# Removal of the STOP debugging switch from the five engine programs and from the weight-piece helpers of the two-block kernel

A Trainium2 kernel in raw Bass, reviewed for correctness before it was run.

## The reference

~~~python
import math
import jax, jax.numpy as jnp
from jax import lax
import numpy as np
D_MODEL = 2048
BATCH = 1
SEQ = 256
DEPTH = 1
MIX_WIDTH = D_MODEL
DIFF_WIDTH = MIX_WIDTH // 2
MLA_WIDTH = MIX_WIDTH - DIFF_WIDTH
DH_DIFF = 64
DV_DIFF = 2 * DH_DIFF
H_DIFF = DIFF_WIDTH // DV_DIFF
QK_NOPE = 128
QK_ROPE = 64
QK_HEAD = QK_NOPE + QK_ROPE
V_MLA = 128
H_MLA = MLA_WIDTH // V_MLA
Q_LORA = 512
KV_LORA = 256
ROPE_THETA = 10000.0
D_FF = ((8 * D_MODEL + 3 * 256 - 1) // (3 * 256)) * 256
REL_BUCKETS = 32
REL_MAX_DIST = 128
Q_BLOCK = 128
EPS = 1e-6
Q_DIFF_COLS = H_DIFF * 2 * DH_DIFF
K_DIFF_COLS = H_DIFF * 2 * DH_DIFF
V_DIFF_COLS = H_DIFF * DV_DIFF
IN_COLS = Q_DIFF_COLS + K_DIFF_COLS + V_DIFF_COLS + Q_LORA + KV_LORA + QK_ROPE
def rms_norm(x, g):
    xf = x.astype(jnp.float32)
    y = xf * lax.rsqrt(jnp.mean(xf * xf, axis=-1, keepdims=True) + EPS)
    return (y * g.astype(jnp.float32)).astype(x.dtype)
def t5_bucket(rel):
    nb = REL_BUCKETS // 2
    max_exact = nb // 2
    base = jnp.where(rel > 0, nb, 0)
    n = jnp.abs(rel)
    nf = jnp.maximum(n, 1).astype(jnp.float32)
    large = max_exact + (jnp.log(nf / max_exact) / math.log(REL_MAX_DIST / max_exact)
                         * (nb - max_exact)).astype(jnp.int32)
    large = jnp.minimum(large, nb - 1)
    return base + jnp.where(n < max_exact, n, large)
def rope_tables(seq):
    pos = jnp.arange(seq, dtype=jnp.float32)
    inv = 1.0 / (ROPE_THETA ** (jnp.arange(0, QK_ROPE, 2, dtype=jnp.float32) / QK_ROPE))
    ang = pos[:, None] * inv[None, :]
    return jnp.cos(ang)[:, None, :], jnp.sin(ang)[:, None, :]
def rope_tail(x, cos, sin):
    nope, pe = x[..., :QK_NOPE], x[..., QK_NOPE:]
    half = QK_ROPE // 2
    x1, x2 = pe[..., :half], pe[..., half:]
    c, s = cos.astype(x.dtype), sin.astype(x.dtype)
    return jnp.concatenate([nope, x1 * c - x2 * s, x2 * c + x1 * s], axis=-1)
def to_blocks(t):
    b, s = t.shape[:2]
    return jnp.moveaxis(t.reshape(b, s // Q_BLOCK, Q_BLOCK, *t.shape[2:]), 1, 0)
def from_blocks(t):
    t = jnp.moveaxis(t, 0, 1)
    return t.reshape(t.shape[0], t.shape[1] * t.shape[2], *t.shape[3:])
def differential_attention(q, k, v, lam, rel_bias):
    s = q.shape[1]
    scale = DH_DIFF ** -0.5
    k_pos = jnp.arange(s, dtype=jnp.int32)
    lam32 = lam.astype(jnp.float32)
    def block(args):
        q_blk, i = args
        logits = jnp.einsum('bqhcd,bkhcd->bchqk', q_blk, k).astype(jnp.float32) * scale
        q_pos = i * Q_BLOCK + jnp.arange(Q_BLOCK, dtype=jnp.int32)
        bias = rel_bias[t5_bucket(k_pos[None, :] - q_pos[:, None])]
        logits = logits + jnp.transpose(bias, (2, 0, 1)).astype(jnp.float32)
        p = jax.nn.softmax(logits, axis=-1)
        a = (p[:, 0] - lam32 * p[:, 1]).astype(v.dtype)
        return jnp.einsum('bhqk,bkhe->bqhe', a, v)
    out = lax.map(block, (to_blocks(q), jnp.arange(s // Q_BLOCK, dtype=jnp.int32)))
    return from_blocks(out)
def latent_attention(q, k, v):
    scale = QK_HEAD ** -0.5
    def block(q_blk):
        logits = jnp.einsum('bqhd,bkhd->bhqk', q_blk, k).astype(jnp.float32) * scale
        p = jax.nn.softmax(logits, axis=-1).astype(v.dtype)
        return jnp.einsum('bhqk,bkhd->bqhd', p, v)
    return from_blocks(lax.map(block, to_blocks(q)))
def first_inputs(seed: int = 0) -> dict:
    key = jax.random.key(seed)
    ks = jax.random.split(key, 24)
    f32 = jnp.float32
    L = DEPTH
    def w(k, shape, fan_in, scale=1.0):
        return jax.random.normal(k, shape, f32) * (scale * fan_in ** -0.5)
    def gain(k, shape):
        return 1.0 + 0.02 * jax.random.normal(k, shape, f32)
    return {
        "x": jax.random.normal(ks[0], (BATCH, SEQ, D_MODEL), f32),
        "c": jax.random.normal(ks[1], (BATCH, D_MODEL), f32),
        "rel_bias": 0.5 * jax.random.normal(ks[2], (REL_BUCKETS, H_DIFF), f32),
        "w_ada": w(ks[3], (L, D_MODEL, 6 * D_MODEL), D_MODEL, 0.5),
        "b_ada": 0.1 * jax.random.normal(ks[4], (L, 6 * D_MODEL), f32),
        "g_norm1": gain(ks[5], (L, D_MODEL)),
        "w_in": w(ks[6], (L, D_MODEL, IN_COLS), D_MODEL),
        "g_q_diff": gain(ks[7], (L, DH_DIFF)),
        "g_k_diff": gain(ks[8], (L, DH_DIFF)),
        "lambda_vecs": 0.1 * jax.random.normal(ks[9], (L, 4, DH_DIFF), f32),
        "g_subln": gain(ks[10], (L, DV_DIFF)),
        "g_q_a": gain(ks[11], (L, Q_LORA)),
        "w_q_b": w(ks[12], (L, Q_LORA, H_MLA * QK_HEAD), Q_LORA),
        "g_kv_a": gain(ks[13], (L, KV_LORA)),
        "w_kv_b": w(ks[14], (L, KV_LORA, H_MLA * (QK_NOPE + V_MLA)), KV_LORA),
        "g_q_mla": gain(ks[15], (L, QK_HEAD)),
        "g_k_mla": gain(ks[16], (L, QK_HEAD)),
        "w_out": w(ks[17], (L, MIX_WIDTH, D_MODEL), MIX_WIDTH),
        "g_norm2": gain(ks[18], (L, D_MODEL)),
        "w_gate": w(ks[19], (L, D_MODEL, D_FF), D_MODEL),
        "w_up": w(ks[20], (L, D_MODEL, D_FF), D_MODEL),
        "w_down": w(ks[21], (L, D_FF, D_MODEL), D_FF),
    }
def first_block(x, c, rel_bias, w_ada, b_ada, g_norm1, w_in, g_q_diff, g_k_diff, lambda_vecs,
              g_subln, g_q_a, w_q_b, g_kv_a, w_kv_b, g_q_mla, g_k_mla, w_out,
              g_norm2, w_gate, w_up, w_down):
    b, s, _ = x.shape
    cos, sin = rope_tables(s)
    c_act = jax.nn.silu(c)
    for l in range(DEPTH):
        lambda_init = 0.8 - 0.6 * math.exp(-0.3 * l)
        mod = c_act @ w_ada[l] + b_ada[l]
        sh1, sc1, gt1, sh2, sc2, gt2 = [m[:, None, :] for m in jnp.split(mod, 6, axis=-1)]
        h = rms_norm(x, g_norm1[l]) * (1 + sc1) + sh1
        proj = h @ w_in[l]
        o = 0
        q_d = proj[..., o:o + Q_DIFF_COLS].reshape(b, s, H_DIFF, 2, DH_DIFF); o += Q_DIFF_COLS
        k_d = proj[..., o:o + K_DIFF_COLS].reshape(b, s, H_DIFF, 2, DH_DIFF); o += K_DIFF_COLS
        v_d = proj[..., o:o + V_DIFF_COLS].reshape(b, s, H_DIFF, DV_DIFF); o += V_DIFF_COLS
        cq = proj[..., o:o + Q_LORA]; o += Q_LORA
        ckv = proj[..., o:o + KV_LORA]; o += KV_LORA
        k_pe = proj[..., o:o + QK_ROPE]
        lv = lambda_vecs[l]
        lam = (jnp.exp(jnp.sum(lv[0] * lv[1])) - jnp.exp(jnp.sum(lv[2] * lv[3]))
               + lambda_init)
        q_d = rms_norm(q_d, g_q_diff[l])
        k_d = rms_norm(k_d, g_k_diff[l])
        a_out = differential_attention(q_d, k_d, v_d, lam, rel_bias)
        a_out = (rms_norm(a_out, g_subln[l]) * (1.0 - lambda_init)).reshape(b, s, DIFF_WIDTH)
        q_m = (rms_norm(cq, g_q_a[l]) @ w_q_b[l]).reshape(b, s, H_MLA, QK_HEAD)
        kv = (rms_norm(ckv, g_kv_a[l]) @ w_kv_b[l]).reshape(b, s, H_MLA, QK_NOPE + V_MLA)
        k_nope, v_m = kv[..., :QK_NOPE], kv[..., QK_NOPE:]
        k_m = jnp.concatenate(
            [k_nope, jnp.broadcast_to(k_pe[:, :, None, :], (b, s, H_MLA, QK_ROPE))], axis=-1)
        q_m = rope_tail(rms_norm(q_m, g_q_mla[l]), cos, sin)
        k_m = rope_tail(rms_norm(k_m, g_k_mla[l]), cos, sin)
        b_out = latent_attention(q_m, k_m, v_m).reshape(b, s, MLA_WIDTH)
        mix = jnp.concatenate([a_out, b_out], axis=-1) @ w_out[l]
        x = x + gt1 * mix
        h2 = rms_norm(x, g_norm2[l]) * (1 + sc2) + sh2
        ffn = (jax.nn.silu(h2 @ w_gate[l]) * (h2 @ w_up[l])) @ w_down[l]
        x = x + gt2 * ffn
    return x
MIX_WIDTH_2 = D_MODEL
GROUP_WIDTH = MIX_WIDTH_2 // 4
HEAD_DIM = 128
N_HEADS_PER_MIXER = GROUP_WIDTH // HEAD_DIM
CHUNK = 128
SHORT_CONV = 3
CONFORMER_CONV = 31
POOL_WINDOWS = (2, 4, 8, 16)
POOL_GROUP = GROUP_WIDTH // len(POOL_WINDOWS)
D_FF_2 = ((8 * D_MODEL // 3 + 255) // 256) * 256
PLE_DIM = 256
A_COLS = 2 * GROUP_WIDTH
B_COLS = 3 * GROUP_WIDTH
C_COLS = 2 * GROUP_WIDTH
D_COLS = GROUP_WIDTH
IN_COLS_2 = A_COLS + B_COLS + C_COLS + D_COLS
def _rms(x, g):
    xf = x.astype(jnp.float32)
    y = xf * lax.rsqrt(jnp.mean(xf * xf, axis=-1, keepdims=True) + EPS)
    return (y * g.astype(jnp.float32)).astype(x.dtype)
def _ln(x, g, b):
    xf = x.astype(jnp.float32)
    mu = jnp.mean(xf, axis=-1, keepdims=True)
    xc = xf - mu
    var = jnp.mean(xc * xc, axis=-1, keepdims=True)
    y = xc * lax.rsqrt(var + EPS) * g.astype(jnp.float32) + b.astype(jnp.float32)
    return y.astype(x.dtype)
def _causal_dwconv(x, w):
    k, c = w.shape
    return lax.conv_general_dilated(
        x, w[:, None, :].astype(x.dtype), window_strides=(1,), padding=[(k - 1, 0)],
        dimension_numbers=("NWC", "WIO", "NWC"), feature_group_count=c)
def _mixer_sgu(z, ln_g, ln_b, w_s, b_s):
    bsz, s, _ = z.shape
    n = s // CHUNK
    z = jax.nn.gelu(z)
    u, v = jnp.split(z, 2, axis=-1)
    v = _ln(v.reshape(bsz, s, N_HEADS_PER_MIXER, HEAD_DIM), ln_g, ln_b)
    v = v.reshape(bsz, n, CHUNK, N_HEADS_PER_MIXER, HEAD_DIM)
    mask = jnp.tril(jnp.ones((CHUNK, CHUNK), dtype=bool))
    wm = jnp.where(mask[None], w_s, jnp.zeros((), w_s.dtype))
    sp = jnp.einsum("hts,bnshd->bnthd", wm, v) + b_s.T[:, :, None]
    out = u.reshape(bsz, n, CHUNK, N_HEADS_PER_MIXER, HEAD_DIM) * sp
    return out.reshape(bsz, s, GROUP_WIDTH)
def _mixer_shortconv(z, conv_w):
    h, bg, cg = jnp.split(z, 3, axis=-1)
    return bg * _causal_dwconv(cg * h, conv_w)
def _mixer_conformer(z, conv_w, conv_b, ln_g, ln_b):
    a, g = jnp.split(z, 2, axis=-1)
    h = a * jax.nn.sigmoid(g)
    h = _causal_dwconv(h, conv_w) + conv_b
    h = _ln(h, ln_g, ln_b)
    return jax.nn.silu(h)
def _mixer_pool(z, pool_w, pool_scale):
    bsz, s, _ = z.shape
    zg = z.reshape(bsz, s, len(POOL_WINDOWS), POOL_GROUP)
    cs = jnp.cumsum(zg.astype(jnp.float32), axis=1)
    pos = jnp.arange(1, s + 1, dtype=jnp.int32)
    pooled = []
    for gi, w in enumerate(POOL_WINDOWS):
        c = cs[:, :, gi]
        lagged = jnp.pad(c, ((0, 0), (w, 0), (0, 0)))[:, :s]
        count = jnp.minimum(pos, w).astype(jnp.float32)
        pooled.append((c - lagged) / count[None, :, None])
    pooled = jnp.stack(pooled, axis=2).astype(z.dtype) - zg
    out = jnp.einsum("bsgc,gcd->bsgd", pooled, pool_w).reshape(bsz, s, GROUP_WIDTH)
    return out * pool_scale
def second_inputs(seed: int = 0) -> dict:
    key = jax.random.key(seed)
    ks = jax.random.split(key, 24)
    f = jnp.float32
    L, D, G, H, hd = DEPTH, D_MODEL, GROUP_WIDTH, N_HEADS_PER_MIXER, HEAD_DIM
    nrm = lambda k, shape, scale: jax.random.normal(k, shape, f) * scale
    gain = lambda k, shape: 1.0 + 0.05 * jax.random.normal(k, shape, f)
    return {
        "x": jax.random.normal(ks[0], (BATCH, SEQ, D), f),
        "p": jax.random.normal(ks[1], (DEPTH, BATCH, SEQ, PLE_DIM), f),
        "norm_mix_g": gain(ks[2], (L, D)),
        "w_in": nrm(ks[3], (L, D, IN_COLS_2), D ** -0.5),
        "sgu_ln_g": gain(ks[4], (L, H, hd)),
        "sgu_ln_b": nrm(ks[5], (L, H, hd), 0.02),
        "sgu_w": nrm(ks[6], (L, H, CHUNK, CHUNK), CHUNK ** -0.5),
        "sgu_b": gain(ks[7], (L, H, CHUNK)),
        "sc_conv_w": nrm(ks[8], (L, SHORT_CONV, G), SHORT_CONV ** -0.5),
        "cf_conv_w": nrm(ks[9], (L, CONFORMER_CONV, G), CONFORMER_CONV ** -0.5),
        "cf_conv_b": nrm(ks[10], (L, G), 0.02),
        "cf_ln_g": gain(ks[11], (L, G)),
        "cf_ln_b": nrm(ks[12], (L, G), 0.02),
        "pool_w": nrm(ks[13], (L, len(POOL_WINDOWS), POOL_GROUP, POOL_GROUP), POOL_GROUP ** -0.5),
        "pool_scale": 0.5 + 0.1 * jax.random.normal(ks[14], (L, G), f),
        "w_out": nrm(ks[15], (L, MIX_WIDTH_2, D), MIX_WIDTH_2 ** -0.5),
        "norm_ffn_g": gain(ks[16], (L, D)),
        "w_gate": nrm(ks[17], (L, D, D_FF_2), D ** -0.5),
        "w_up": nrm(ks[18], (L, D, D_FF_2), D ** -0.5),
        "w_down": nrm(ks[19], (L, D_FF_2, D), D_FF_2 ** -0.5),
        "norm_ple_g": gain(ks[20], (L, D)),
        "w_ple_gate": nrm(ks[21], (L, D, D), D ** -0.5),
        "w_ple_proj": nrm(ks[22], (L, PLE_DIM, D), PLE_DIM ** -0.5),
        "final_norm_g": gain(ks[23], (D,)),
    }
def second_block(x, p, norm_mix_g, w_in, sgu_ln_g, sgu_ln_b, sgu_w, sgu_b, sc_conv_w,
              cf_conv_w, cf_conv_b, cf_ln_g, cf_ln_b, pool_w, pool_scale, w_out,
              norm_ffn_g, w_gate, w_up, w_down, norm_ple_g, w_ple_gate, w_ple_proj,
              final_norm_g):
    h = x
    split_at = [A_COLS, A_COLS + B_COLS, A_COLS + B_COLS + C_COLS]
    for i in range(DEPTH):
        y = _rms(h, norm_mix_g[i])
        z = y @ w_in[i]
        za, zb, zc, zd = jnp.split(z, split_at, axis=-1)
        oa = _mixer_sgu(za, sgu_ln_g[i], sgu_ln_b[i], sgu_w[i], sgu_b[i])
        ob = _mixer_shortconv(zb, sc_conv_w[i])
        oc = _mixer_conformer(zc, cf_conv_w[i], cf_conv_b[i], cf_ln_g[i], cf_ln_b[i])
        od = _mixer_pool(zd, pool_w[i], pool_scale[i])
        h = h + jnp.concatenate([oa, ob, oc, od], axis=-1) @ w_out[i]
        y = _rms(h, norm_ffn_g[i])
        h = h + (jax.nn.silu(y @ w_gate[i]) * (y @ w_up[i])) @ w_down[i]
        y = _rms(h, norm_ple_g[i])
        h = h + jax.nn.sigmoid(y @ w_ple_gate[i]) * (p[i] @ w_ple_proj[i])
    return _rms(h, final_norm_g)
def setup_inputs(seed=0):
    out = dict(first_inputs(seed))
    for name, value in second_inputs(seed + 1).items():
        if name != "x":
            out[name + "_2"] = value
    return out
def reference(
    x, c, rel_bias, w_ada, b_ada, g_norm1, w_in, g_q_diff, g_k_diff, lambda_vecs, g_subln,
    g_q_a, w_q_b, g_kv_a, w_kv_b, g_q_mla, g_k_mla, w_out, g_norm2, w_gate, w_up, w_down, p_2,
    norm_mix_g_2, w_in_2, sgu_ln_g_2, sgu_ln_b_2, sgu_w_2, sgu_b_2, sc_conv_w_2, cf_conv_w_2,
    cf_conv_b_2, cf_ln_g_2, cf_ln_b_2, pool_w_2, pool_scale_2, w_out_2, norm_ffn_g_2, w_gate_2,
    w_up_2, w_down_2, norm_ple_g_2, w_ple_gate_2, w_ple_proj_2, final_norm_g_2,
):
    x = first_block(
        x, c, rel_bias, w_ada, b_ada, g_norm1, w_in, g_q_diff, g_k_diff, lambda_vecs, g_subln,
        g_q_a, w_q_b, g_kv_a, w_kv_b, g_q_mla, g_k_mla, w_out, g_norm2, w_gate, w_up, w_down,
    )
    return second_block(
        x, p_2, norm_mix_g_2, w_in_2, sgu_ln_g_2, sgu_ln_b_2, sgu_w_2, sgu_b_2, sc_conv_w_2,
        cf_conv_w_2, cf_conv_b_2, cf_ln_g_2, cf_ln_b_2, pool_w_2, pool_scale_2, w_out_2,
        norm_ffn_g_2, w_gate_2, w_up_2, w_down_2, norm_ple_g_2, w_ple_gate_2, w_ple_proj_2,
        final_norm_g_2,
    )
_drawn_inputs = setup_inputs
def setup_inputs(seed=0):
    import zlib
    import numpy as np
    out = dict(_drawn_inputs(seed))
    spreads = {}
    factors = {'g_norm1': 8.0,
     'g_q_diff': 8.0,
     'g_k_diff': 8.0,
     'lambda_vecs': 8.0,
     'g_subln': 24.021,
     'g_q_a': 8.0,
     'g_kv_a': 8.0,
     'g_q_mla': 8.0,
     'g_k_mla': 8.0,
     'g_norm2': 7.48,
     'sgu_ln_g_2': 49.6,
     'sgu_ln_b_2': 200.0,
     'sgu_b_2': 37.192,
     'cf_conv_b_2': 86.373,
     'cf_ln_g_2': 200.0,
     'cf_ln_b_2': 200.0,
     'norm_ple_g_2': 200.0,
     'norm_mix_g_2': 5.242,
     'pool_w_2': 3.689,
     'pool_scale_2': 8.0,
     'norm_ffn_g_2': 8.0,
     'p_2': 8.0,
     'w_ple_gate_2': 8.0,
     'w_ple_proj_2': 8.0}
    for name, (base, spread) in spreads.items():
        noise = np.random.default_rng([zlib.crc32(name.encode()), seed]).standard_normal(out[name].shape)
        drawn = base * np.exp(spread * noise) if base else spread * noise
        out[name] = __import__('jax').numpy.asarray(drawn.astype(out[name].dtype))
    for name, factor in factors.items():
        out[name] = (out[name] * factor).astype(out[name].dtype)
    return out
~~~

## The kernel before

This version passed the check below.

Parts that the change does not touch are left out, as marked.

~~~python
import math
from contextlib import ExitStack
import concourse.bass as bass
import numpy as np
from concourse import mybir
F32 = mybir.dt.float32
F32R = mybir.dt.float32r
I32 = mybir.dt.int32
ALU = mybir.AluOpType
ACT = mybir.ActivationFunctionType
AX = mybir.AxisListType
P = 128
S = 256
TT = S // P
D = 2048
KT = D // P
NW = 512
PK = 2
UP = KT // PK
DFF = 5632
FFN_STEPS = DFF // NW
RAW, SPLIT, ADA = 4, 2, 4
HEADS = 8
DH = 64
NOPE, ROPE, QK = 128, 64, 192
VW = 128
LAMBDA_INIT = 0.8 - 0.6 * math.exp(-0.3 * 0)
EPS = 1e-6
REL_BUCKETS, REL_MAX_DIST = 32, 128
GELU_C = math.sqrt(2.0 / math.pi)
CONF_TAPS, SHORT_TAPS = 31, 3
POOL_WINDOWS = (2, 4, 8, 16)
# ... lines 33 to 63 left out
FIRST, PIECES = stages()
IN1_ORDER = (6, 7)
IN2_ORDER = (5, 6, 0, 1, 2, 3, 4, 7)
def build(nc, io):
    with ExitStack() as ctx:
        def sem(name):
            return ctx.enter_context(nc.semaphore(name))
# ... lines 71 to 162 left out
        ps = ctx.enter_context(nc.psum_tensor("ps", [P, 8, NW], F32))
        rel_dram = nc.dram_tensor("rel_dram", (HEADS, P, 2 * S), F32, kind="Internal").ap()
# ... lines 165 to 202 left out
        ada_view = io["w_ada"].rearrange("(k p) n -> p k n", p=P)
        def sp_block2(sp, piece):
            def units(name, view, order):
                for n, u in enumerate(order):
                    for j in range(UP):
                        p = FIRST[name] + n * UP + j
                        if name == "in2" and (n, j) == (0, RAW):
                            sp.wait_ge(x_ready, 2)
                            for dst, key in ((sgu_g, "sgu_ln_g_2"), (sgu_b, "sgu_ln_b_2")):
                                sp.dma_start(dst[:, :], bass.AP(io[key].tensor, 0, [[0, P], [1, NW]])).then_inc(block2_landed, 16)
                            sp.dma_start(sgu_rows[:, :, :], io["sgu_w_2"].rearrange("h t s -> t h s")).then_inc(block2_landed, 16)
                            sp.dma_start(pool_w[:, :, :], io["pool_w_2"].rearrange("g c d -> c g d")).then_inc(block2_landed, 16)
                            sp.dma_start(pool_m[:, :, :, :], io["pool_m"].rearrange("(t p) w s -> p t w s", p=P)).then_inc(block2_landed, 16)
                        piece(p, p % RAW, view, j, slice(u * NW, u * NW + NW))
            units("in2", w2_view["w_in_2"], IN2_ORDER)
            units("out2", w2_view["w_out_2"], range(4))
            def before_ffn2():
                sp.wait_ge(x_ready, 3)
                sp.dma_start(p_rows[:, :, :], io["p_2"].rearrange("b (t p) c -> p (b t) c", p=P)
                             if len(io["p_2"].shape) == 3 else io["p_2"].rearrange("(t p) c -> p t c", p=P)).then_inc(p_landed, 16)
                sp.dma_start(final_g[:, :], bass.AP(io["final_norm_g_2"].tensor, 0, [[0, P], [1, D]])).then_inc(final_landed, 16)
            sp_ffn(sp, piece, "ffn2", w2_view["w_gate_2"], w2_view["w_up_2"], w2_view["w_down_2"], before_ffn2)
            for u in range(4):
# ... lines 226 to 229 left out
            for t in range(TT):
                sp.wait_ge(last_ready, t + 1)
                sp.dma_start(out[:, t, :], result[:, t, :]).then_inc(out_landed, 16)
            sp.wait_ge(out_landed, TT * 16)
        def sp_ffn(sp, piece, name, g_view, u_view, d_view, between=None):
            f = FIRST[name]
            for m in range(2 * UP):
                if m == RAW and between:
                    between()
                elif m == RAW:
                    sp.wait_ge(unit_read, N_OUT1)
                    sp.dma_start(gate[:, :], bass.AP(io["b_ada"].tensor, 5 * D, [[0, P], [1, D]])).then_inc(gate_landed, 16)
                piece(f + m, (f + m) % RAW, (g_view, u_view)[m // UP], m % UP, slice(0, NW))
            with sp.Fori(0, FFN_STEPS - 1) as i:
# ... lines 244 to 259 left out
        def _(sp):
            def piece(p, slot, view, j, cols, width=NW):
                if not isinstance(p, int) or p >= RAW:
                    sp.wait_ge(lo_ready, p - RAW + 1)
                k0 = j * PK
                sp.dma_start(raw[:, slot, :, 0:width], view[:, k0:k0 + PK, cols]).then_inc(raw_landed[slot], 16)
            def ada(n, slot, kt, first):
                if not isinstance(n, int) or n >= ADA:
                    sp.wait_ge(ada_used, n - ADA + 1)
                cols = slice(first + slot * 1024, first + slot * 1024 + 1024)
                src = ada_view[:, kt, cols] if isinstance(kt, int) else ada_view[:, bass.ds(kt, 1), cols].rearrange("p o n -> p (o n)")
                sp.dma_start(ada_raw[:, slot, :], src).then_inc(ada_landed[slot], 16)
            sp.dma_start(x[:, :, :], io["x"].rearrange("b (t p) d -> p (b t) d", p=P)).then_inc(x_landed, 16)
            sp.dma_start(gate[:, :], bass.AP(io["b_ada"].tensor, 2 * D, [[0, P], [1, D]])).then_inc(gate_landed, 16)
            for q in range(4):
                ada(q, q, 0, 0)
# ... lines 276 to 279 left out
            for n, u in enumerate(IN1_ORDER):
                width = NW if u == 6 else 832 - NW
                for j in range(UP):
                    piece(n * UP + j, j % RAW, v, j, slice(u * NW, u * NW + width), width)
                    m = n * UP + j
                    ada(64 + m, m % ADA, m // ADA, 2 * D)
            with sp.Fori(0, 3) as i:
                for m in range(2 * UP):
                    piece(i * 16 + 16 + m, m % RAW, v, m % UP, bass.ds(i * (2 * NW) + (m // UP) * NW, NW))
                    ada(i * 16 + 80 + m, m % ADA, i * 4 + 4 + m // ADA, 2 * D)
            p = FIRST["q_b"]
            for u in range(3):
                for j in range(2):
                    piece(p, p % RAW, w_view["w_q_b"], j, slice(u * NW, u * NW + NW))
                    p += 1
            for u in range(4):
                piece(p, p % RAW, w_view["w_kv_b"], 0, slice(u * NW, u * NW + NW))
                p += 1
            for m in range(RAW):
                piece(FIRST["out1"] + m, (FIRST["out1"] + m) % RAW, w_view["w_out"], m, slice(0, NW))
            sp.wait_ge(rel_stored, 16)
            for h in range(HEADS):
                if h >= 2:
                    sp.wait_ge(bias_used, h - 1)
                for t in range(TT):
                    src = bass.AP(rel_dram.tensor, h * P * 2 * S + S - 1 - t * P, [[2 * S - 1, P], [1, S]])
                    sp.dma_start(bias[:, h % 2, t, :], src).then_inc(bias_landed[h % 2], 16)
                for m in range(8):
                    n = 8 * h + m
                    ada(128 + n, n % ADA, n // ADA, 4 * D)
            for m in range(RAW, 2 * UP):
                p = FIRST["out1"] + m
                piece(p, p % RAW, w_view["w_out"], m % UP, slice(m // UP * NW, m // UP * NW + NW))
            for m in range(2 * UP, 4 * UP):
                p = FIRST["out1"] + m
                piece(p, p % RAW, w_view["w_out"], m % UP, slice(m // UP * NW, m // UP * NW + NW))
            sp_ffn(sp, piece, "ffn1", w_view["w_gate"], w_view["w_up"], w_view["w_down"])
            if STOP == 1:
                sp.wait_ge(x_ready, 2)
                sp.dma_start(io["out"].rearrange("b (t p) d -> p (b t) d", p=P), x[:, :, :]).then_inc(out_landed, 16)
                sp.wait_ge(out_landed, 16)
            else:
                sp_block2(sp, piece)
        def act_block2(env, operand_hi, sum_squares, scale_x):
            act, split, splits, split_body = env
            f = FIRST["in2"]
            act.wait_ge(x_ready, 2)
            sum_squares(3)
            scale_x(3)
            operand_hi(fm_hi, 8, AUX["in2"])
            def part_split(k, g):
                act.wait_ge(part_ready, k + 1)
                act.activation(mix_hi[:, 4 * g:4 * g + 4, :].rearrange("p k t -> p (k t)"),
                               part[:, k % 2, :, :].rearrange("p k t -> p (k t)"), ACT.Copy).then_inc(part_hi, 1)
            splits(f + 2, f + 18)
            act.wait_ge(unit_read, N_OUT1 + 2)
            act.activation(work[:, 0, :].rearrange("p (t n) -> p t n", t=TT), z[:, :, 3072:3584], ACT.Tanh,
                           scale=0.5).then_inc(conf_tanh, 1)
            splits(f + 18, f + 58)
            for t in range(TT):
                act.wait_ge(gelu_in, t + 1)
                act.activation(work[:, t, :], work[:, t, :], ACT.Tanh, scale=GELU_C).then_inc(gelu_tanh, 1)
            splits(f + 58, f + 62)
            act.wait_ge(conf_y, 1)
            act.activation(part[:, 1, :, :], conv[:, :, :], ACT.Tanh, scale=0.5).then_inc(conf_silu, 1)
            splits(f + 62, f + 66)
            for k, g in enumerate(MIX_ORDER):
                part_split(k, g)
            splits(f + 66, FIRST["ffn2"] + 2)
            act.wait_ge(x_ready, 3)
            sum_squares(4)
            scale_x(4)
            operand_hi(fm_hi, 8, AUX["ffn2"])
            operand_hi(p_hi, 1, AUX["p"])
            act_ffn(env, "ffn2", FFN_STEPS)
            act.wait_ge(x_ready, 4)
            sum_squares(5)
            scale_x(5)
            splits(FIRST["ple_p"] + 2, FIRST["ple_g"] + 2)
            operand_hi(fm_hi, 8, AUX["ple"])
            g = FIRST["ple_g"]
            for u in range(4):
                splits(g + UP * u + 2, g + UP * (u + 1) + 2)
                act.wait_ge(pieces_used, g + UP * (u + 1))
                if u >= 2:
                    act.wait_ge(x_ready, 4 + u - 1)
                act.activation(emb_t[:, u % 2, :, :], ps[:, 2 * ((35 + u) % 2):2 * ((35 + u) % 2) + 2, :], ACT.Tanh, scale=0.5)\
                   .then_inc(emb_tanh, 1)
            act.wait_ge(x_ready, 8)
            sum_squares(6)
        def act_ffn(env, name, done):
            act, split, splits, split_body = env
            f = FIRST[name]
            def gate_tanh(j, used):
                act.wait_ge(pieces_used, used)
                act.activation(silu_t[:, :, :], ps[:, 0:2, :], ACT.Tanh, scale=0.5).then_inc(tanh_done, 1)
            def hidden_hi(n):
                act.wait_ge(hidden_turned, n)
                act.activation(hid_hi[:, :, :].rearrange("p k t -> p (k t)"), ps[:, 2:4, :].rearrange("p b t -> p (b t)"), ACT.Copy)\
                   .then_inc(hid_hi_ready, 1)
            splits(f + 2, f + 10)
            gate_tanh(0, f + 8)
            splits(f + 10, f + 18)
            with act.Fori(0, FFN_STEPS - 1) as i:
                hidden_hi(i + done + 1)
                split_body(i, f + 18, 24, range(8))
                gate_tanh(i, i * 24 + f + 24)
                split_body(i, f + 18, 24, range(8, 24))
            hidden_hi(done + FFN_STEPS)
            splits(f + 18 + 24 * (FFN_STEPS - 1), f + 26 + 24 * (FFN_STEPS - 1))
        @block.scalar
        def _(act):
            counts = {"stage": 0}
            def split(p, slot4, slot2, rounds, width=NW):
                act.wait_ge(raw_landed[slot4], rounds)
                if not isinstance(p, int) or p >= SPLIT:
                    act.wait_ge(pieces_used, p - SPLIT + 1)
                act.activation(w_hi[:, slot2, :, 0:width], raw[:, slot4, :, 0:width], ACT.Copy).then_inc(hi_ready, 1)
            def splits(a, b, width=NW):
                for p in range(a, min(b, 370 if STOP == 1 else PIECES)):
                    split(p, p % RAW, p % SPLIT, 16 * (p // RAW + 1), width)
            def split_loop(a, n, body):
                with act.Fori(0, n) as i:
                    split_body(i, a, body, range(body))
            def split_body(i, a, body, which):
                for m in which:
                    p = a + m
                    split(i * body + p, p % RAW, p % SPLIT, i * (16 * body // RAW) + 16 * (p // RAW + 1))
            def operand_hi(dst, banks, first_bank):
                for k in range(banks):
                    b = counts["stage"]
                    act.wait_ge(aux_drained, first_bank + k + 1)
                    act.activation(dst[:, 2 * k:2 * k + 2, :].rearrange("p k t -> p (k t)"), stage[:, b % 4, :], ACT.Copy)\
                       .then_inc(stage_hi, 1)
                    counts["stage"] += 1
            def sum_squares(n):
                act.activation(y[:, 0, :], x[:, 0, :], ACT.Square, accum_out=ssq[:, 0:1]).then_inc(sumsq_act, 1)
            def scale_x(n):
                act.wait_ge(rstd_ready, n)
                for q in range(4):
                    act.activation(y[:, 0, q * NW:(q + 1) * NW], x[:, 0, q * NW:(q + 1) * NW], ACT.Copy,
                                   scale=rstd[:, 0:1]).then_inc(y_scaled, 1)
            act_ffn_env = (act, split, splits, split_body)
            def rows(dst, r0, n, name, off=0):
                act.dma_start(dst[r0:r0 + n, :], bass.AP(io[name].tensor, off, [[P, n], [1, P]])).then_inc(small_landed, 16)
            for name, r0, off in (("c", 0, 0), ("g_norm1", 16, 0), ("b_ada", 32, 0), ("b_ada", 48, D),
                                  ("g_norm2", 64, 0), ("b_ada", 80, 3 * D), ("b_ada", 96, 4 * D), ("norm_mix_g_2", 112, 0)):
# ... lines 427 to 432 left out
            for name, r in (("g_q_diff", 71), ("g_k_diff", 72)):
                act.dma_start(rows_b[r:r + 1, :].rearrange("o (c d) -> o c d", c=2),
                              bass.AP(io[name].tensor, 0, [[0, 1], [0, 2], [1, DH]])).then_inc(small_landed, 16)
            rows(rows_c, 0, 4 * CONF_TAPS, "cf_conv_w_2")
            act.dma_start(onehot[:, :], io["rel_onehot"]).then_inc(small_landed, 16)
            act.dma_start(rel[:, :], io["rel_bias"]).then_inc(small_landed, 16)
            act.dma_start(lam_rows[:, :, :], bass.AP(io["lambda_vecs"].tensor, 0, [[0, P], [DH, 4], [1, DH]])).then_inc(small_landed, 16)
            for dst, name in ((gq_rope, "g_q_mla"), (gk_rope, "g_k_mla")):
                act.dma_start(dst[:, :], bass.AP(io[name].tensor, NOPE, [[0, P], [1, ROPE]])).then_inc(small_landed, 16)
            act.dma_start(cs[:, :, :], io["rope"].rearrange("(t p) c -> p t c", p=P)).then_inc(small_landed, 16)
            act.wait_ge(x_landed, 16)
            sum_squares(1)
            scale_x(1)
            act.wait_ge(c_ready, 1)
            act.activation(c_tanh[:, :], col_a[:, 0:KT], ACT.Tanh, scale=0.5).then_inc(c_tanh_ready, 1)
# ... lines 448 to 474 left out
            def copy_heads(n):
# ... lines 476 to 478 left out
                if n < HEADS:
                    gains = (col_b[:, 71:72], col_b[:, 72:73])
                else:
                    gains = (col_b[:, 73:74], col_b[:, 74:75])
                for a in range(2):
# ... lines 484 to 487 left out
            def exps(n):
                act.wait_ge(maxes, n + 1)
                comps = 2 if n < HEADS else 1
                if n >= HEADS + 2:
                    act.wait_ge(mix_turned, n - 1)
                for c in range(comps):
                    for t in range(TT):
                        k = 2 * c + t
                        if n < HEADS:
                            src, scale = probs[:, n % 2, c, t, :], 1.0
                        else:
                            src, scale = ps[:, 2 * (n % 2), t * S:(t + 1) * S], QK ** -0.5
                        last = act.activation(probs[:, n % 2, c, t, :], src, ACT.Exp, bias=row_max[:, n % 2, k:k + 1],
                                              scale=scale, accum_out=row_sum[:, n % 2, k:k + 1])
                last.then_inc(exps_done, 1)
            def copy_mix(n):
                act.wait_ge(mix_turned, n + 1)
                if n >= 2:
                    act.wait_ge(pv_done, n - 1)
                act.activation(mixed_t[:, n % 2, :, :].rearrange("p k t -> p (k t)"), ps[:, 6, :], ACT.Copy).then_inc(mix_copied, 1)
            copy_heads(0)
            for s in range(2 * HEADS + 1):
                if s + 1 < 2 * HEADS:
                    copy_heads(s + 1)
                if s < 2 * HEADS:
                    exps(s)
                if s >= 1:
                    copy_mix(s - 1)
            operand_hi(fm_hi, 8, AUX["mix1"])
            splits(76, FIRST["ffn1"] + 2)
            act.wait_ge(x_ready, 1)
            sum_squares(2)
            scale_x(2)
            operand_hi(fm_hi, 8, AUX["h2"])
            act_ffn(act_ffn_env, "ffn1", 0)
            if STOP != 1:
                act_block2(act_ffn_env, operand_hi, sum_squares, scale_x)
        def pool_block2(pool, rests, rest_loop, operand_lo):
            f = FIRST["in2"]
            pool.wait_ge(block2_landed, 5 * 16)
            pool.affine_select(out=sgu_rows[:, :, :], in_=sgu_rows[:, :, :], compare_op=ALU.is_ge, fill=0.0, base=0,
                               pattern=[[0, 4], [-1, P]], channel_multiplier=1).then_inc(sgu_masked, 1)
            operand_lo((fm_hi, fm_lo), 8)
            rests(f + 2, f + 66)
            for k, g in enumerate(MIX_ORDER):
                pool.wait_ge(part_hi, k + 1)
                pool.tensor_tensor(mix_lo[:, 4 * g:4 * g + 4, :], part[:, k % 2, :, :], mix_hi[:, 4 * g:4 * g + 4, :],
                                   ALU.subtract).then_inc(part_lo, 1)
            rests(f + 66, FIRST["ffn2"] + 2)
            operand_lo((fm_hi, fm_lo), 8)
            operand_lo((p_hi, p_lo), 1)
            pool_ffn(rests, rest_loop, "ffn2")
            rests(FIRST["ple_p"] + 2, FIRST["ple_g"] + 2)
            operand_lo((fm_hi, fm_lo), 8)
            rests(FIRST["ple_g"] + 2, PIECES)
        def pool_ffn(rests, rest_loop, name):
            f = FIRST[name]
            rests(f + 2, f + 18)
            rest_loop(f + 18, FFN_STEPS - 1, 24)
            rests(f + 18 + 24 * (FFN_STEPS - 1), f + 26 + 24 * (FFN_STEPS - 1))
        @block.gpsimd
        def _(pool):
            counts = {"stage": 0}
            def rest(p, slot4, slot2, width=NW):
                pool.wait_ge(hi_ready, p + 1)
                pool.tensor_tensor(w_lo[:, slot2, :, 0:width], raw[:, slot4, :, 0:width], w_hi[:, slot2, :, 0:width],
                                   ALU.subtract).then_inc(lo_ready, 1)
            def rests(a, b, width=NW):
                for p in range(a, min(b, 370 if STOP == 1 else PIECES)):
                    rest(p, p % RAW, p % SPLIT, width)
            def rest_loop(a, n, body):
                with pool.Fori(0, n) as i:
                    for m in range(body):
                        p = a + m
                        rest(i * body + p, p % RAW, p % SPLIT)
            def operand_lo(dst, banks):
                for k in range(banks):
                    b = counts["stage"]
                    pool.wait_ge(stage_hi, b + 1)
                    pool.tensor_tensor(dst[1][:, 2 * k:2 * k + 2, :].rearrange("p k t -> p (k t)"), stage[:, b % 4, :],
                                       dst[0][:, 2 * k:2 * k + 2, :].rearrange("p k t -> p (k t)"), ALU.subtract)\
                        .then_inc(stage_lo, 1)
                    counts["stage"] += 1
            pool.memset(ident[:, :], 0.0).then_inc(pool_step, 1)
            pool.memset(ones[:, :], 1.0).then_inc(consts_ready, 1)
            pool.memset(unit_gain[:, :], 1.0).then_inc(consts_ready, 1)
            pool.wait_ge(pool_step, 1)
            pool.affine_select(out=ident[:, :], in_=ident[:, :], compare_op=ALU.not_equal, fill=1.0, base=0,
                               pattern=[[-1, P]], channel_multiplier=1).then_inc(consts_ready, 1)
            rests(0, 2)
            operand_lo((fm_hi, fm_lo), 8)
            rests(2, 8)
            rests(8, 16, 832 - NW)
            rest_loop(16, 3, 16)
            rests(64, 66)
            operand_lo((cq_hi, cq_lo), 2)
            operand_lo((ckv_hi, ckv_lo), 1)
            rests(66, 76)
            operand_lo((fm_hi, fm_lo), 8)
            rests(76, FIRST["ffn1"] + 2)
            operand_lo((fm_hi, fm_lo), 8)
            pool_ffn(rests, rest_loop, "ffn1")
            if STOP != 1:
                pool_block2(pool, rests, rest_loop, operand_lo)
        def dve_block2(env):
            dve, link, aux, rsqrt = env["dve"], env["link"], env["aux"], env["rsqrt"]
            mean_to_rstd, norm_x, operand, copy_unit = env["mean_to_rstd"], env["norm_x"], env["operand"], env["copy_unit"]
            f = FIRST["in2"]
            norm_x(3)
            operand(8, col_a[:, 112:128])
            link(dve.memset(padded[:, :, 0:30], 0.0))
            def z_unit(n):
                u = IN2_ORDER[n]
                copy_unit(N_OUT1 + n, f + UP * (n + 1), lambda t: z[:, t, u * NW:(u + 1) * NW])
            bank = aux()
            dve.tensor_copy(sgu_wt[:, :, :].rearrange("p h t -> p (h t)"), bank).then_inc(aux_drained, 1)
            z_unit(0)
            z_unit(1)
            gate_c = work[:, 0, :].rearrange("p (t n) -> p t n", t=TT)
            dve.wait_ge(conf_tanh, 1)
            link(dve.tensor_scalar(work[:, 0, :], work[:, 0, :], 1.0, 0.5, ALU.add, ALU.mult))
            dve.tensor_tensor(gate_c, gate_c, z[:, :, 2560:3072], ALU.mult).then_inc(conf_ready, 1)
            z_unit(2)
            def pad_in():
                for k in range(2):
                    bank = aux()
                    ins = dve.tensor_copy(padded[:, 2 * k:2 * k + 2, 30:30 + S], bank.rearrange("p (e t) -> p e t", e=2))
                    ins.then_inc(aux_drained, 1)
                dve.wait_ge(aux_drained, env["counts"]["aux"])
            pad_in()
            for b in range(4):
# ... lines 619 to 629 left out
            dve.scalar_tensor_tensor(conv[:, :, :], bank, -1.0 / NW, conv[:, :, :], ALU.mult, ALU.add).then_inc(aux_drained, 1)
            dve.wait_ge(aux_drained, env["counts"]["aux"])
            dve.tensor_tensor(part[:, 0, :, :], conv[:, :, :], conv[:, :, :], ALU.mult).then_inc(sq_ready, 1)
            dve.wait_ge(unit_read, N_OUT1 + 4)
# ... lines 634 to 639 left out
            dve.tensor_scalar(padded[:, 0, 30:30 + S], bank[:, 0:S], 1.0 / NW, EPS, ALU.mult, ALU.add).then_inc(aux_drained, 1)
            dve.wait_ge(aux_drained, env["counts"]["aux"])
            v_, r_, t_ = padded[:, 0, 30:30 + S], padded[:, 1, 30:30 + S], padded[:, 2, 30:30 + S]
            rsqrt(r_, v_, t_)
# ... lines 644 to 679 left out
            for t in range(TT):
# ... lines 681 to 684 left out
                last.then_inc(aux_drained, 1)
            dve.wait_ge(aux_drained, env["counts"]["aux"])
            dve.sem_inc(su_ready, 1)
            for k in range(2):
                bank = aux()
                dve.tensor_copy(part[:, 1, 2 * k:2 * k + 2, :].rearrange("p k t -> p (k t)"), bank).then_inc(aux_drained, 1)
            dve.wait_ge(aux_drained, env["counts"]["aux"])
            dve.sem_inc(part_ready, 1)
            pad_in()
# ... lines 694 to 703 left out
            for k in range(2):
                bank = aux()
                dve.tensor_tensor(part[:, 0, 2 * k:2 * k + 2, :].rearrange("p k t -> p (k t)"), bank,
                                  conv[:, 2 * k:2 * k + 2, :].rearrange("p k t -> p (k t)"), ALU.mult).then_inc(aux_drained, 1)
            dve.wait_ge(aux_drained, env["counts"]["aux"])
            dve.sem_inc(part_ready, 1)
            for k in range(2):
                bank = aux()
                dve.tensor_copy(conv[:, 2 * k:2 * k + 2, :].rearrange("p k t -> p (k t)"), bank).then_inc(aux_drained, 1)
            dve.wait_ge(aux_drained, env["counts"]["aux"])
            dve.sem_inc(pooled_ready, 1)
            dve.wait_ge(part_lo, 2)
            for k in range(2):
# ... lines 717 to 720 left out
                last.then_inc(aux_drained, 1)
            dve.wait_ge(aux_drained, env["counts"]["aux"])
            dve.sem_inc(part_ready, 1)
            for u in range(4):
# ... lines 725 to 740 left out
            for u in range(4):
# ... lines 742 to 746 left out
                link(dve.tensor_tensor(e, e, emb[:, :, cols], ALU.mult))
                dve.tensor_tensor(x[:, :, cols], x[:, :, cols], e, ALU.add).then_inc(x_ready, 1)
                dve.wait_ge(x_ready, 5 + u)
            link(dve.scalar_tensor_tensor(y[:, 1, :], x[:, 1, :], 1.0, x[:, 1, :], ALU.mult, ALU.mult, accum_out=ssq[:, 1:2]))
            dve.wait_ge(sumsq_act, 6)
            mean_to_rstd(2, D)
            dve.wait_ge(final_landed, 16)
            for t in range(TT):
                dve.scalar_tensor_tensor(result[:, t, :], x[:, t, :], rstd[:, t:t + 1], final_g[:, :], ALU.mult, ALU.mult)\
                   .then_inc(last_ready, 1)
        def dve_ffn(env, name, done, acc):
            dve, link = env["dve"], env["link"]
            f = FIRST[name]
# ... lines 760 to 800 left out
        def _(dve):
            counts = {"step": 0, "aux": 0, "stage": 0}
            def link(ins):
                counts["step"] += 1
                ins.then_inc(step, 1)
                dve.wait_ge(step, counts["step"])
            def aux():
                b = counts["aux"]
# ... lines 809 to 1036 left out
            def read_pv(n):
                dve.wait_ge(pv_done, n + 1)
                src = ps[:, 7, 0:TT * VW].rearrange("p (t d) -> p t d", t=TT)
                if n < HEADS:
                    last = dve.tensor_copy(y[:, :, n * VW:(n + 1) * VW], src)
                else:
                    for t in range(TT):
                        last = dve.tensor_scalar(y[:, t, n * VW:(n + 1) * VW], src[:, t, :], row_inv[:, n % 2, t:t + 1], None, ALU.mult)
# ... lines 1045 to 1069 left out
            for u in range(4):
                dve.wait_ge(pieces_used, FIRST["out1"] + UP * (u + 1))
                for t in range(TT):
                    last = dve.tensor_tensor(evac2[:, t, :], ps[:, 2 * ((15 + u) % 2) + t, :], gate[:, u * NW:(u + 1) * NW], ALU.mult)
                last.then_inc(unit_read, 1)
                dve.wait_ge(unit_read, 16 + u)
                for t in range(TT):
                    last = dve.tensor_tensor(x[:, t, u * NW:(u + 1) * NW], x[:, t, u * NW:(u + 1) * NW], evac2[:, t, :], ALU.add)
                link(last)
            dve.sem_inc(x_ready, 1)
            bank = aux()
            link(dve.tensor_tensor(gain2[:, :], bank[:, 0:KT], col_a[:, 96:112], ALU.add))
            dve.sem_inc(aux_drained, 1)
            link(dve.scalar_tensor_tensor(gain2[:, :], gain2[:, :], 1.0, col_a[:, 64:80], ALU.add, ALU.mult))
            norm_x(2)
            operand(8, gain2, shift2)
            dve.wait_ge(gate_landed, 32)
            for q in range(4):
                bank = aux()
                dve.tensor_tensor(gate[:, q * NW:(q + 1) * NW], bank, gate[:, q * NW:(q + 1) * NW], ALU.add)\
                   .then_inc(aux_drained, 1)
            link(dve.memset(y[:, :, :], 0.0))
            dve_ffn(env, "ffn1", 0, y)
            dve.sem_inc(x_ready, 1)
            if STOP != 1:
                dve_block2(env)
        def pe_block2(env, counts):
            pe, fill, turn_tiles, turn_y, product, unit = (env[k] for k in ("pe", "fill", "turn_tiles", "turn_y", "product", "unit"))
            f = FIRST["in2"]
            turn_y(3)
            pe.wait_ge(sgu_masked, 1)
            bank = fill()
            for h in range(4):
                last = pe.transpose(bank[:, h * P:(h + 1) * P], sgu_rows[:, h, :], ident[:, :])
            last.then_inc(aux_filled, 1)
            pe.wait_ge(stage_lo, 35)
            def z_unit(n):
                unit(N_OUT1 + n, fm_hi, fm_lo, KT, f + UP * n)
            def token_tiles(tile):
                return lambda kt, t: tile[:, t, kt * P:(kt + 1) * P]
            def column_sums(tile):
                bank = fill()
                for b in range(4):
                    last = pe.matmul(bank[:, 0:S], ones[:, :], tile[:, b, :], start=b == 0, stop=b == 3)
                last.then_inc(aux_filled, 1)
            z_unit(0)
            z_unit(1)
            z_unit(2)
            pe.wait_ge(conf_ready, 1)
            turn_tiles(2, token_tiles(work[:, 0, :].rearrange("p (t n) -> p t n", t=TT)))
# ... lines 1120 to 1167 left out
            for u in range(4):
                unit(N_OUT2 + 4 + u, fm_hi, fm_lo, KT, FIRST["ple_g"] + UP * u)
        def pe_ffn(env, name, done, units, aux_before):
            pe, product = env["pe"], env["product"]
            f = FIRST[name]
# ... lines 1173 to 1202 left out
        def _(pe):
# ... lines 1204 to 1288 left out
            def turn_heads(n):
                if n == 0:
                    pe.wait_ge(aux_drained, counts["aux"])
                    pe.wait_ge(qk_ready, 1)
                else:
# ... lines 1294 to 1330 left out
            def turn_mix(n):
                if n < HEADS:
                    pe.wait_ge(mix_ready, n + 1)
                else:
                    pe.wait_ge(exps_done, n + 1)
                if n >= 1:
                    pe.wait_ge(mix_copied, n)
                for k in range(2):
                    for t in range(TT):
                        src = mixed[:, n % 2, t, k * P:(k + 1) * P] if n < HEADS else probs[:, n % 2, 0, t, k * P:(k + 1) * P]
                        last = pe.transpose(ps[:, 6, k * S + t * P:k * S + (t + 1) * P], src, ident[:, :])
                last.then_inc(mix_turned, 1)
            def head_values(n):
# ... lines 1344 to 1346 left out
                for t in range(TT):
                    for k in range(2):
                        v = qkv[:, k, 2048 + n * VW:2048 + (n + 1) * VW] if n < HEADS else kv_mla[:, k, n - HEADS, NOPE:NOPE + VW]
                        last = pe.matmul(ps[:, 7, t * VW:(t + 1) * VW], mixed_t[:, n % 2, k, t * P:(t + 1) * P], v,
                                         start=k == 0, stop=k == 1)
                last.then_inc(pv_done, 1)
            turn_heads(0)
            for s in range(2 * HEADS + 2):
                if s + 1 < 2 * HEADS:
                    turn_heads(s + 1)
                if s < 2 * HEADS:
                    head_logits(s)
                if s >= 2:
                    head_values(s - 2)
                if 1 <= s <= 2 * HEADS:
                    turn_mix(s - 1)
            pe.wait_ge(pv_read, 2 * HEADS)
            pe.wait_ge(sub_ready, 1)
            turn_tiles(8, lambda kt, t: y[:, t, kt * P:(kt + 1) * P])
            pe.wait_ge(stage_lo, 19)
            for u in range(4):
                unit(15 + u, fm_hi, fm_lo, KT, FIRST["out1"] + UP * u)
            pe.wait_ge(ada_used, 192)
            bank = fill()
            vector_columns(bank, 0, 0).then_inc(aux_filled, 1)
            turn_y(2)
            vector_rows(1)
            pe.wait_ge(stage_lo, 27)
            pe_ffn(pe_env, "ffn1", 0, N_OUT1, counts["aux"])
            if STOP != 1:
                pe_block2(pe_env, counts)
STOP = 0
N_SMALL = 30
N_OUT1, N_OUT2 = 19, 31
MIX_ORDER = (2, 0, 1, 3)
LEAD = 4
AUX = {"h1": 3, "cq": 11, "ckv": 13, "mix1": 19, "h2": 28, "in2": 40, "ffn2": 65, "p": 73, "ple": 74}
CONSTANTS = {"rel_onehot": rel_onehot, "rope": rope_tables, "pool_m": pool_matrices}
def kernel(**inputs):
    import numpy as _np
    import concourse.bacc as _bacc
    from concourse.bass_utils import run_bass_kernel_spmd as _run
    nc = _bacc.Bacc("TRN2", target_bir_lowering=False, num_devices=1)
    arrays, io = {}, {}
    for name, a in list(inputs.items()) + [(k, f()) for k, f in CONSTANTS.items()]:
        a = _np.ascontiguousarray(a)
        if a.ndim > 1 and a.shape[0] == 1 and name not in ("x", "c"):
            a = a.reshape(a.shape[1:])
        arrays[f"in_{name}"] = a
        io[name] = nc.dram_tensor(f"in_{name}", a.shape, F32, kind="ExternalInput").ap()
    io["out"] = nc.dram_tensor("out_0", (1, S, D), F32, kind="ExternalOutput").ap()
    build(nc, io)
    r = _run(nc, [arrays], core_ids=[0])
    return r.results[0]["out_0"]
~~~

## The change

The kernel carried a module constant `STOP` that could end the program after the first block for debugging. The change removes the constant and makes every engine go straight on into its second-block program. The helpers `splits` and `rests`, whose upper bound depended on that switch, become plain loops from `a` to `b`. The emitted program is meant to be that of the full two-block kernel with `STOP = 0`.

~~~diff
--- before.py
+++ after.py
@@ -313,14 +313,9 @@
             for m in range(2 * UP, 4 * UP):
                 p = FIRST["out1"] + m
                 piece(p, p % RAW, w_view["w_out"], m % UP, slice(m // UP * NW, m // UP * NW + NW))
             sp_ffn(sp, piece, "ffn1", w_view["w_gate"], w_view["w_up"], w_view["w_down"])
-            if STOP == 1:
-                sp.wait_ge(x_ready, 2)
-                sp.dma_start(io["out"].rearrange("b (t p) d -> p (b t) d", p=P), x[:, :, :]).then_inc(out_landed, 16)
-                sp.wait_ge(out_landed, 16)
-            else:
-                sp_block2(sp, piece)
+            sp_block2(sp, piece)
         def act_block2(env, operand_hi, sum_squares, scale_x):
             act, split, splits, split_body = env
             f = FIRST["in2"]
             act.wait_ge(x_ready, 2)
@@ -395,9 +390,9 @@
                 if not isinstance(p, int) or p >= SPLIT:
                     act.wait_ge(pieces_used, p - SPLIT + 1)
                 act.activation(w_hi[:, slot2, :, 0:width], raw[:, slot4, :, 0:width], ACT.Copy).then_inc(hi_ready, 1)
             def splits(a, b, width=NW):
-                for p in range(a, min(b, 370 if STOP == 1 else PIECES)):
+                for p in range(a, b):
                     split(p, p % RAW, p % SPLIT, 16 * (p // RAW + 1), width)
             def split_loop(a, n, body):
                 with act.Fori(0, n) as i:
                     split_body(i, a, body, range(body))
@@ -519,10 +514,9 @@
             sum_squares(2)
             scale_x(2)
             operand_hi(fm_hi, 8, AUX["h2"])
             act_ffn(act_ffn_env, "ffn1", 0)
-            if STOP != 1:
-                act_block2(act_ffn_env, operand_hi, sum_squares, scale_x)
+            act_block2(act_ffn_env, operand_hi, sum_squares, scale_x)
         def pool_block2(pool, rests, rest_loop, operand_lo):
             f = FIRST["in2"]
             pool.wait_ge(block2_landed, 5 * 16)
             pool.affine_select(out=sgu_rows[:, :, :], in_=sgu_rows[:, :, :], compare_op=ALU.is_ge, fill=0.0, base=0,
@@ -552,9 +546,9 @@
                 pool.wait_ge(hi_ready, p + 1)
                 pool.tensor_tensor(w_lo[:, slot2, :, 0:width], raw[:, slot4, :, 0:width], w_hi[:, slot2, :, 0:width],
                                    ALU.subtract).then_inc(lo_ready, 1)
             def rests(a, b, width=NW):
-                for p in range(a, min(b, 370 if STOP == 1 else PIECES)):
+                for p in range(a, b):
                     rest(p, p % RAW, p % SPLIT, width)
             def rest_loop(a, n, body):
                 with pool.Fori(0, n) as i:
                     for m in range(body):
@@ -586,10 +580,9 @@
             operand_lo((fm_hi, fm_lo), 8)
             rests(76, FIRST["ffn1"] + 2)
             operand_lo((fm_hi, fm_lo), 8)
             pool_ffn(rests, rest_loop, "ffn1")
-            if STOP != 1:
-                pool_block2(pool, rests, rest_loop, operand_lo)
+            pool_block2(pool, rests, rest_loop, operand_lo)
         def dve_block2(env):
             dve, link, aux, rsqrt = env["dve"], env["link"], env["aux"], env["rsqrt"]
             mean_to_rstd, norm_x, operand, copy_unit = env["mean_to_rstd"], env["norm_x"], env["operand"], env["copy_unit"]
             f = FIRST["in2"]
@@ -1090,10 +1083,9 @@
                    .then_inc(aux_drained, 1)
             link(dve.memset(y[:, :, :], 0.0))
             dve_ffn(env, "ffn1", 0, y)
             dve.sem_inc(x_ready, 1)
-            if STOP != 1:
-                dve_block2(env)
+            dve_block2(env)
         def pe_block2(env, counts):
             pe, fill, turn_tiles, turn_y, product, unit = (env[k] for k in ("pe", "fill", "turn_tiles", "turn_y", "product", "unit"))
             f = FIRST["in2"]
             turn_y(3)
@@ -1372,11 +1364,9 @@
             turn_y(2)
             vector_rows(1)
             pe.wait_ge(stage_lo, 27)
             pe_ffn(pe_env, "ffn1", 0, N_OUT1, counts["aux"])
-            if STOP != 1:
-                pe_block2(pe_env, counts)
-STOP = 0
+            pe_block2(pe_env, counts)
 N_SMALL = 30
 N_OUT1, N_OUT2 = 19, 31
 MIX_ORDER = (2, 0, 1, 3)
 LEAD = 4
~~~

## The check

The check is the build for the chip, then a run in the instruction-level simulator with its race detector on. The run must end, and the outputs must be finite and agree with the reference within bounds. The ways it can end:

A. it passes
B. a data race: two accesses to the same memory (SBUF, PSUM or DRAM) that nothing orders, a PSUM bank conflict among them
C. a semaphore race: a wait that different increments can meet, or an increment or clear that is not ordered with a wait and can change what the wait sees
D. deadlock or hang: instructions wait on each other for ever, whether the build finds the cycle, the simulator stops, or the run times out
E. NaN or inf turns up in an output or on the way
F. wrong values: finite, but they differ from the reference by more than the check allows
G. a read of memory that was never written or still holds another tile's data, or an access out of bounds
H. the build refuses the kernel: no space, an operand or instruction that the hardware rules do not allow, or a check of the builder such as low-precision accumulation
I. the chip stops the program with an error

## The review, before the run

**Branches on `STOP`.** With `STOP = 0` every `if STOP != 1` branch was already taken, and SP took the `else`. The calls to `sp_block2`, `act_block2`, `pool_block2`, `dve_block2` and `pe_block2` stay at the same point of each engine's program. The removed SP branch wrote `out` early and was never emitted. No visible reader of `STOP` remains. A reader in the omitted lines would be a NameError, which is unlikely.

**The bound in `splits` and `rests`.** The old bound was `min(b, 370 if STOP == 1 else PIECES)`. With `STOP = 0` this was still `min(b, PIECES)`, so the edit drops a live clamp along with the dead 370. What matters is whether any caller passes `b > PIECES`.

Piece numbering, from the visible code:
- in1 takes 16 + 48 pieces, 0 to 63.
- q_b takes 6 and kv_b takes 4, so out1 starts at 74.
- out1 takes 32, so ffn1 starts at 106.
- ffn1 takes 11 × 24 = 264, so in2 starts at 370. This matches the constant in the old clamp.
- in2 takes 64, so out2 starts at 434, and ffn2 starts at 466 and ends at 730.
- ple_p has 256 rows, one piece of `PK` = 2 k-tiles per unit, hence 4 pieces. ple_g starts at 734.
- ple_g is four units of `UP` = 8 pieces, so `PIECES` = 766.

**Callers of `rests` (Pool).** The last is `rests(FIRST["ple_g"] + 2, PIECES)`, which ends at 766. The final FFN call ends at f + 266 = 732. All are within range.

**Callers of `splits` (ACT).** The FFN calls and the calls in in2 and out2 end well below 766. The ple_g loop runs `splits(g + UP * u + 2, g + UP * (u + 1) + 2)`. For u = 3 that is `splits(760, 768)`. The old clamp cut it to 760 to 765; the new loop also emits p = 766 and p = 767.

**What p = 766 does.** `split` first executes `act.wait_ge(raw_landed[slot4], rounds)` with slot 766 % 4 = 2 and rounds 16 × (191 + 1) = 3072. SP loads slot 2 for p = 2, 6, …, 762. That is 191 loads, so the semaphore ends at 3056. No later DMA raises `raw_landed[2]`, because PE's last unit `FIRST["ple_g"] + UP * u` consumes pieces up to 765 and SP has nothing further to load. The wait cannot be met.

**Consequence.** ACT stops before the last `act.activation(emb_t...)`, so `emb_tanh` gains only three of its four increments in this stage. DVE needs the fourth tanh for its last column group, so `x_ready` stays at 7. Neither `act.wait_ge(x_ready, 8)` nor DVE's final normalisation is reached. SP then waits for ever at `sp.wait_ge(last_ready, t + 1)`. Even apart from DVE, ACT alone never finishes. Pool ends after piece 765, and PE can finish its products.

**Could the totals hide this?** If `PIECES` were 768, the earlier version would have split 766 and 767 as well, and SP would have had to load them. Four units of eight pieces leave no such loads. The absolute numbers do not matter: b exceeds the end of ple_g by two in any numbering.

**Other checks.**
- Races: no access is added before ACT blocks. The extra splits would write `w_hi` only after the unmet wait.
- PSUM banks, slot reuse in `raw` and `w_hi`, and the `stage` and `aux` counts are unchanged for pieces 0 to 765.
- Shapes, dtypes and SBUF space are unchanged, so the build has no new operand to refuse.
- Numerics up to the stop are unchanged, and no wrong output is reached because the run does not end.

The place that deserves the least trust is ACT's last `splits` call in the ple_g loop, which relied on the clamp.

Chances: A 3%, B 0.5%, C 0.5%, D 94%, E 0.2%, F 0.3%, G 0.5%, H 0.8%, I 0.2%.

Forecast: D

## The result

The version deadlocked.

~~~text
DeadlockException: Deadlock detected!
simulate(): machine quiescent with 9 timeline(s) still parked — deadlock:
  core 0 I-11329: parked on SemWait { wait: SyncWait { sync_type: semaphore, id: 97, ant_name: Some("barrier_Pool_Activation_PE_DVE_SP_release"), wait_mode: sem_ge_imm, wait_value: Some(1), wait_reg: None }, receive_overhead_ns: 12 }
  core 0 I-11335: parked on SemWait { wait: SyncWait { sync_type: semaphore, id: 96, ant_name: Some("barrier_Pool_Activation_PE_DVE_SP_gather"), wait_mode: sem_ge_imm, wait_value: Some(4), wait_reg: None }, receive_overhead_ns: 8 }
  core 0 I-1486: parked on SemWait { wait: SyncWait { sync_type: semaphore, id: 182, ant_name: Some("last_ready"), wait_mode: sem_ge_imm, wait_value: Some(1), wait_reg: None }, receive_overhead_ns: 0 }
  core 0 I-3001: parked on SemWait { wait: SyncWait { sync_type: semaphore, id: 102, ant_name: Some("raw_landed2"), wait_mode: sem_ge_imm, wait_value: Some(3072), wait_reg: None }, receive_overhead_ns: 4 }
  core 0 I-5897: parked on SemWait { wait: SyncWait { sync_type: semaphore, id: 181, ant_name: Some("emb_tanh"), wait_mode: sem_ge_imm, wait_value: Some(4), wait_reg: None }, receive_overhead_ns: 7 }
  core 0 I-5899: parked on DeviceAcquire { device: Engine { engine: DVE, component: WAIT_STAGE }, role: OTHER, parts: DeviceParts { mask: 65535, mode: 0 } }
  core 0 I-5901: parked on DeviceAcquire { device: Engine { engine: DVE, component: WAIT_STAGE }, role: OTHER, parts: DeviceParts { mask: 65535, mode: 0 } }
  core 0 I-5903: parked on DeviceAcquire { device: Engine { engine: DVE, component: WAIT_STAGE }, role: OTHER, parts: DeviceParts { mask: 65535, mode: 0 } }
  core 0 I-5905: parked on DeviceAcquire { device: Engine { engine: DVE, component: WAIT_STAGE }, role: OTHER, parts: DeviceParts { mask: 65535, mode: 0 } }
  The program has branches, so an instruction said to be still to come may never run.
  Core 0: ACT is stuck at I-3001 (EventSemaphore, just before kernel.py:392): raw_landed2 (Sem102) is 3056 and must be >= 3072. Everything found on this core that adds to it has run; SP I-1478 (DMACopy, kernel.py:265) is the last in program order.
  Core 0: PL is stuck at I-11335 (EventSemaphore, just after kernel.py:547): barrier_Pool_Activation_PE_DVE_SP_gather (Sem96) is 1 and must be >= 4. SP I-11332 (Drain, just after kernel.py:232) would add 1, but comes 3 instructions after I-1486, where SP is stuck; 2 more instructions would add to it.
[cut]
~~~

## The repair

A later version passed the same check. Against the failing version:

~~~diff
--- before.py
+++ after.py
@@ -385,19 +385,19 @@
         @block.scalar
         def _(act):
             counts = {"stage": 0}
             def split(p, slot4, slot2, rounds, width=NW):
                 act.wait_ge(raw_landed[slot4], rounds)
                 if not isinstance(p, int) or p >= SPLIT:
                     act.wait_ge(pieces_used, p - SPLIT + 1)
                 act.activation(w_hi[:, slot2, :, 0:width], raw[:, slot4, :, 0:width], ACT.Copy).then_inc(hi_ready, 1)
             def splits(a, b, width=NW):
-                for p in range(a, b):
+                for p in range(a, min(b, PIECES)):
                     split(p, p % RAW, p % SPLIT, 16 * (p // RAW + 1), width)
             def split_loop(a, n, body):
                 with act.Fori(0, n) as i:
                     split_body(i, a, body, range(body))
             def split_body(i, a, body, which):
                 for m in which:
                     p = a + m
                     split(i * body + p, p % RAW, p % SPLIT, i * (16 * body // RAW) + 16 * (p // RAW + 1))
             def operand_hi(dst, banks, first_bank):
@@ -541,19 +541,19 @@
             rests(f + 18 + 24 * (FFN_STEPS - 1), f + 26 + 24 * (FFN_STEPS - 1))
         @block.gpsimd
         def _(pool):
             counts = {"stage": 0}
             def rest(p, slot4, slot2, width=NW):
                 pool.wait_ge(hi_ready, p + 1)
                 pool.tensor_tensor(w_lo[:, slot2, :, 0:width], raw[:, slot4, :, 0:width], w_hi[:, slot2, :, 0:width],
                                    ALU.subtract).then_inc(lo_ready, 1)
             def rests(a, b, width=NW):
-                for p in range(a, b):
+                for p in range(a, min(b, PIECES)):
                     rest(p, p % RAW, p % SPLIT, width)
             def rest_loop(a, n, body):
                 with pool.Fori(0, n) as i:
                     for m in range(body):
                         p = a + m
                         rest(i * body + p, p % RAW, p % SPLIT)
             def operand_lo(dst, banks):
                 for k in range(banks):
                     b = counts["stage"]
~~~

## Which parts matter

Each of these was run through the same check:

- only the part of the repair at lines 394 to 394 (from `for p in range(a, b):`) of the failing version: passed the check
- only the part of the repair at lines 550 to 550 (from `for p in range(a, b):`) of the failing version: deadlocked, as before

## Why

**The fault.** The change removed a live bound along with a dead one. The old line in `splits` was `for p in range(a, min(b, 370 if STOP == 1 else PIECES)):`. With `STOP = 0` that is `min(b, PIECES)`, so the clamp worked in every normal run. The new line is `for p in range(a, b):`.

One caller on ACT relied on the clamp. In the `ple_g` part of `act_block2` the call is `splits(g + UP * u + 2, g + UP * (u + 1) + 2)`. ACT splits two pieces ahead, so each call ends two pieces past its unit. For u = 0, 1 and 2 those two pieces belong to the next unit. For u = 3 there is no next unit.

**The arithmetic.** Counted from the visible loops, `ple_g` starts at piece 734 and holds 4 × 8 = 32 pieces, so `PIECES` is 766. The last call is `splits(760, 768)`. Pieces 760 to 765 exist; 766 and 767 do not.

For p = 766, `split` first runs `act.wait_ge(raw_landed[slot4], rounds)` with slot 766 % 4 = 2 and rounds 16 × (191 + 1) = 3072. Slot 2 is loaded for p = 2, 6, …, 762, which is 191 loads and 191 × 16 = 3056. The tool reports exactly this: `raw_landed2 (Sem102) is 3056 and must be >= 3072`. It adds that everything found on the core that raises it has already run.

**How the stop spreads.** There is no cycle at the head; ACT waits for a load that no engine issues.
- ACT's wait stands in code order before the fourth `act.activation(emb_t[:, u % 2, :, :], ...)`, so `emb_tanh` stays at three.
- DVE is parked on `emb_tanh` at 4. Its increments of `last_ready` come later in its program.
- SP has issued all its weight loads and is parked on `last_ready` at 1, before its first output store.
- Pool ran to its end and is parked at the closing barrier, where the gather semaphore is 1 of 4. By elimination the one parked on the release semaphore is PE. The report is cut, so this is not printed.

**The repair.** It puts `min(b, PIECES)` back in both helpers. The runs of the parts decide between them. The line in `splits` (394) alone passed. The line in `rests` (550) alone deadlocked as before.

This agrees with the calls. Pool's last one is `rests(FIRST["ple_g"] + 2, PIECES)`, and no other visible call of `rests` goes past the end. The clamp in `rests` therefore changes nothing that is emitted.

The repair of `splits` is a cure. Four waits (one on `raw_landed` and one on `pieces_used` for each piece) and two copies for pieces that do not exist are no longer emitted, and what remains is the sequence of the version that passed.

The other edits have nothing to do with the fault. The five block-2 calls and the removal of `STOP` stayed in the version that passed.

Writing the bound in the caller, as Pool does, would be another way to remove the fault; not run. The lines with `stages()` and SP's `ple_g` loads are left out, so 766 rests on counting. The tool's 3056 and 3072 confirm it.

## On a chip

It would do harm on a chip: ACT would wait for a semaphore value that nothing produces, and the kernel would never end. This rests on the code's counts and on the Trainium skill's page "Debugging Trainium Hangs", which names unsatisfiable semaphore waits as a cause of hangs; no run on a chip is shown.

## The review in hindsight

The review was right. The deciding step was to notice that the edit "drops a live clamp along with the dead 370", and then to test every caller against the end of the piece list instead of reading the edit as removal of dead code. `splits(760, 768)` followed, and with it the semaphore, the slot and both values, 3056 and 3072, as the tool later printed them. The predicted chain from ACT through the fourth `emb_tanh` to DVE and then SP's wait on `last_ready` also matches the parked instructions.

One link was weakly argued. The review said no later DMA raises `raw_landed[2]` "because PE's last unit" consumes pieces up to 765. What PE consumes does not bound what SP loads; SP's own loop in `units` does, and its call for `ple_g` is among the lines left out. The visible support is Pool's explicit end at `PIECES`, with the loops of ACT and PE that give `ple_g` four units of `UP` pieces. The conclusion held.

## What to carry to other kernels

When a debugging switch is removed from an expression, evaluate the expression at the switch's normal value and keep what remains. Here `min(b, 370 if STOP == 1 else PIECES)` becomes `min(b, PIECES)`, not `b`. Where a bound is taken away, evaluate every caller's last trip, above all in loops that run some pieces ahead of their consumer. Then compare the last wait's value with the total its producer ever adds.
